# A change to a kernel

A Trainium2 kernel in raw Bass. Each change is traced through the code before it is run; then its result is given, and at the end why.

## The inputs

From the reference program:

~~~python
D_MODEL = 1024
BATCH = 1
SEQ = 512
DEPTH = 2
HEAD_DIM = 64
ROPE_THETA = 10000.0
BLOCK = 128
NORM_EPS = 1e-6
NEG_INF = -1e30
DA_HEADS = D_MODEL // (2 * HEAD_DIM)
DA_QK = DA_HEADS * 2 * HEAD_DIM
DA_V = DA_HEADS * 2 * HEAD_DIM
WINDOW = 128
SW_HEADS = D_MODEL // HEAD_DIM
SW_KV_HEADS = 4
SW_GROUP = SW_HEADS // SW_KV_HEADS
FFN_HIDDEN = ((8 * D_MODEL // 3 + 255) // 256) * 256
N_A = DEPTH // 2
N_B = DEPTH - N_A
GRID_W = 64
CTX_LEN = 256
A_WIDTH = 512
B_WIDTH = 512
A_CONV = 3
B_CONV = 31
AB_IN = 3 * A_WIDTH + 2 * B_WIDTH
AB_OUT = A_WIDTH + B_WIDTH
N_HEADS = 16
N_KV_HEADS = 4
Q_GROUP = N_HEADS // N_KV_HEADS
Q_W = N_HEADS * HEAD_DIM
KV_W = N_KV_HEADS * HEAD_DIM
D_FF = 2816
FFN_CONV = 3
EPS = 1e-6
NEG_INF_2 = -1e30
N_EVEN = (DEPTH + 1) // 2
N_ODD = DEPTH // 2
_drawn_inputs = setup_inputs
def setup_inputs(seed=0):
    out = dict(first_inputs(seed))
    for name, value in second_inputs(seed + 1).items():
        if name != "x":
            out[name + "_2"] = value
    return out
def setup_inputs(seed=0):
    import zlib
    import numpy as np
    out = dict(_drawn_inputs(seed))
    spreads = {}
    factors = {'ffn_norm': 3.273,
     'da_q_norm': 3.487,
     'da_k_norm': 3.353,
     'da_lambda': 3.36,
     'da_subln': 3.102,
     'kv_norm': 8.0,
     'k_norm': 8.0,
     'sw_q_norm': 8.0,
     'sw_sinks': 30.795,
     'ctx_2': 12.54,
     'norm_mix_2': 8.0,
     'norm_ffn_2': 64.0,
     'conv_b_bias_2': 200.0,
     'ln_b_gain_2': 200.0,
     'ln_b_bias_2': 200.0,
     'sinks_2': 8.0,
     'final_norm_2': 24.229,
     'c_ctx_2': 3.214,
     'conv_b_2': 6.582,
     'w_qkv_2': 2.681,
     'w_o_2': 2.706}
    for name, (base, spread) in spreads.items():
        noise = np.random.default_rng([zlib.crc32(name.encode()), seed]).standard_normal(out[name].shape)
        drawn = base * np.exp(spread * noise) if base else spread * noise
        out[name] = __import__('jax').numpy.asarray(drawn.astype(out[name].dtype))
    for name, factor in factors.items():
        out[name] = (out[name] * factor).astype(out[name].dtype)
    return out
~~~

## The kernel

This version passes the check below. Parts that the changes do not touch are left out, as marked.

~~~python
import math
import numpy as np
import concourse.bass as bass
from concourse import mybir
from contextlib import ExitStack
F32 = mybir.dt.float32
F32R = mybir.dt.float32r
BF16 = mybir.dt.bfloat16
I32 = mybir.dt.int32
ALU = mybir.AluOpType
ACT = mybir.ActivationFunctionType
AX = mybir.AxisListType.X
P = 128
D = 1024
KT_D = D // P
SEQ = 512
CTX = 256
ALL = SEQ + CTX
HD = 64
EPS = 1e-6
NEG = -1e30
F_TILES = 22
F_PARTS = [8, 8, 6]
# ... lines 24 to 29 stand in the diff
            ("ln_gain", 4), ("ln_bias", 4), ("conv_ffn0", 132), ("conv_ffn1", 132), ("subln", 1)]
ROW_COLS = [("da_qk_norm", 256), ("sw_q_norm", 64), ("k_norm", 64), ("da_lambda", 256),
            ("sinks1", 16), ("sinks2", 16), ("inv_freq", 32)]
def offsets(cols):
# ... lines 34 to 40 left out
def make_plan():
    stages = []
    n = dict(block=0, lin=0, tile=0, gate=0, conv=0, norm=0, hset=0, rms=0, ht=0)
    loads = [0, 0, 0, 0]
    def add(kind, blocks, **kw):
        st = dict(kind=kind, nb=blocks, loads0=list(loads), **{key + "0": v for key, v in n.items()}, **kw)
        n["block"] += blocks
        if kind == "heads":
            loads[0] += blocks
        elif kind in ("kv", "q"):
# ... lines 51 to 56 left out
        n["tile"] += {"ffn": blocks // 2, "cffn": blocks // 2, "mix_b": blocks}.get(kind, 0)
        n["gate"] += {"ffn": blocks // 2, "cffn": blocks // 2, "mix_a": blocks // 2, "mix_c": blocks // 2}.get(kind, 0)
        n["conv"] += blocks if kind == "cffn" else 0
        if kind == "resid":
# ... lines 61 to 64 left out
        if stages[-1]["kind"] == "norm" and stages[-1].get("late"):
            st["late"] = stages[-1]
        stages.append(st)
    def norm(**kw):
        stages.append(dict(kind="norm", lin0=n["lin"], norm0=n["norm"], hset0=n["hset"], rms0=n["rms"], ht0=n["ht"], **kw))
# ... lines 70 to 73 left out
    def ffn(up_kind, layer, toks, tag, next_toks, gates=None, feed=None):
# ... lines 75 to 88 left out
        for part, tiles in enumerate(F_PARTS):
            last = part == len(F_PARTS) - 1
            add(up_kind, 2 * tiles, k=KT_D, toks=toks, w=f"{tag}up{layer}_{part}", src="H", layer=layer, t0=t0,
                mod=mod_of(tiles // 2, 3))
            add("resid", KT_D, k=tiles, toks=toks, w=f"{tag}down{layer}_{part}", src=src, gates=gates,
                squares=next_toks if last else 0, feed=feed if last else None, mod=None if last else mod_of(2, 4))
            t0 += tiles
    norm(toks=SEQ, late=True)
    add("heads", 8, w="da_qkv")
    add("resid", KT_D, k=KT_D, toks=SEQ, w="da_wo", src="O", gates=None, squares=SEQ, ready=7)
    norm(gain="ffn_norm0", toks=SEQ)
    ffn("ffn", 0, SEQ, "f", SEQ, feed="none")
    norm(toks=SEQ, late=True)
    add("kv", 2, w="sw_kv", tag="a", ctx=False, wgain="kv_norm")
    add("q", 4, w="sw_q", tag="a", ctx=False, wgain="attn_norm1")
    add("resid", KT_D, k=KT_D, toks=SEQ, w="sw_wo", src="O", gates=None, squares=SEQ)
    norm(gain="ffn_norm1", toks=SEQ)
    ffn("ffn", 1, SEQ, "f", ALL)
    norm(gain=(0, 0), toks=ALL)
    add("mix_c", 8, k=KT_D, toks=ALL, w="in_c", src="H")
    add("mix_a", 8, k=KT_D, toks=ALL, w="in_a", src="H")
    add("mix_b", 4, k=KT_D, toks=ALL, w="in_b", src="H")
    layernorm = dict(kind="layernorm", lin0=n["lin"], tile0=n["tile"])
# ... lines 112 to 120 left out
    add("resid", KT_D, k=KT_D, toks=SEQ, w="g_wo", src="O", gates=(1, 16), squares=SEQ)
    norm(gain=(1, 1), toks=SEQ)
    ffn("cffn", 1, SEQ, "c", SEQ, gates=(1, 40))
    norm(gain="final_norm", toks=SEQ, final=True)
    ring = [st for st in stages if "nb" in st]
    for st, after in zip(ring, ring[1:] + [None]):
        st["after"] = after
    for st, before in zip(ring, [None] + ring[:-1]):
        st["before"] = before
    return stages
def trig_split(period):
    parts, rest = [], period
    for _ in range(2):
# ... lines 134 to 138 left out
def program(nc, dram, out):
    stages = make_plan()
    stack = ExitStack()
    with stack:
        def sbuf(name, shape, dt=F32, where=stack):
            return where.enter_context(nc.sbuf_tensor(name, shape, dt))
        def sem(name):
            return stack.enter_context(nc.semaphore(name))
# ... lines 147 to 175 left out
        sw_vb = sbuf("sw_vb", [P, 2, 13 * HD])
# ... lines 177 to 181 left out
        def layout(*items):
            at = ExitStack()
            got = [sbuf(name, shape, dt, at) for name, shape, dt in items]
            at.close()
            return got
        hx_hi, hx_lo, hc_hi, hc_lo, a_hi, a_lo = layout(
# ... lines 188 to 196 stand in the diff
        mod_w = [mod_w[:, 0, :], mod_w[:, 1, :], mod_w[:, 2, :], mod_w3[:]]
        mod_out = [wk[:, :, 512:768], mod_out[:].rearrange("p (a n) -> p a n", a=4)]
        _, da_qk, da_v, da_T, o_hi, o_lo, da_osb, da_tab_c, da_tab_s, da_osq, da_aT = layout(
            ("da_gap", [P, 8 * D], F32), ("da_qk", [P, 4, 256], F32), ("da_v", [P, 2, 4, P], F32),
            ("da_T", [P, 2, D], F32), ("o_hi", [P, KT_D, SEQ], F32R), ("o_lo", [P, KT_D, SEQ], F32R),
            ("da_osb", [P, 4, P], F32), ("da_tab_c", [P, 4, 4, HD], F32), ("da_tab_s", [P, 4, 4, HD], F32),
            ("da_osq", [P, 4 * P], F32), ("da_aT", [P, D], F32))
        _, sw_t, sw_dup, sw_qa, sw_qb, sw_osb, sw_invb, sw_raw, _, sw_k, sw_pt = layout(
# ... lines 205 to 208 left out
        _, kv_tmp, _, sw_sq = layout(
            ("kv_gap", [P, 8 * D], F32), ("kv_tmp", [P, 4 * D], F32), ("kv_gap2", [P, 8 * D], F32),
            ("sw_sq", [P, 4, ALL], F32))
        _, second_raw = layout(("second_gap", [P, 16 * D], F32), ("second_raw", [P, 3 * D], F32))
# ... lines 213 to 216 left out
        _, sw_va = layout(("va_gap", [P, 12 * D], F32), ("sw_va", [P, 2, 4 * D], F32))
# ... lines 218 to 222 left out
        def ps_of(st, s, a=0, b=ALL):
            if st["toks"] == SEQ:
# ... lines 225 to 231 left out
        s_ev = sem("psum_evacuated")
        s_gate = sem("gate_ready")
        s_ahi = sem("a_hi_ready")
        s_a = sem("a_ready")
# ... lines 236 to 247 left out
        s_whi0 = sem("first_w_hi_ready")
        s_wlo0 = sem("first_w_lo_ready")
        s_hhi = sem("h_hi_ready")
        s_h = sem("h_ready")
# ... lines 252 to 257 stand in the diff
        s_ctx = sem("context_loaded")
        s_cact = sem("c_act_ready")
        s_modl = [sem(f"mod_loaded{u}") for u in range(4)]
        s_modd = sem("mod_summed")
        s_trig = sem("trig_args_ready")
        s_trigd = sem("trig_done")
        s_ln = {k: sem(f"ln_{k}") for k in ("conv", "mu", "cent", "sq", "ss", "ms", "pw", "rb", "t", "s")}
# ... lines 265 to 268 left out
        s_da = {k: sem(f"da_{k}") for k in names}
        sw_names = ("kpj", "ktr", "pj", "trq", "sc", "tre", "av", "spr",
                    "kpe", "khi", "pje", "rot", "qhi", "ex", "ete", "invb", "ohi", "sinke",
                    "krms", "krope", "klo", "rms", "rope", "qlo", "mx", "sinkx", "inv", "vzero", "invw", "osb", "olo", "kpr", "pr", "whi")
# ... lines 273 to 278 stand in the diff
                         if st.get("mod") and st["mod"]["layer"] == 0 and u < st["mod"]["per"]) for u in range(4)]
        MOD_TILES = 48
        def padded(q):
            return u_pad[:, q, :] if q < 3 else wk[:, 1, :]
        def segs(toks):
            return [(0, SEQ, 0)] + ([(SEQ, ALL, 1)] if toks == ALL else [])
        def vcol(name, i=0):
            o = VEC[name][0]
            return vec[:, o + i:o + i + 1]
# ... lines 288 to 290 left out
        def gain_of(st, kt, c):
# ... lines 292 to 294 left out
            return vcol(st["gain"], kt)
# ... lines 296 to 304 left out
        def span(st, p, x):
            n = P * len(key_tiles(st, p // 2 % 4))
            if st["ctx"]:
                end = 512 * (2 + 2 * x) + CTX
# ... lines 309 to 334 left out
        def v_cols(j, g, x):
            at = HD * (2 * j + 1 - x)
            return (sw_va if g < 2 else sw_vb)[:, g % 2, at:at + P]
# ... lines 338 to 341 left out
        def slot_of(st, b):
            if st["kind"] == "heads":
                return 3 * D, 0, 3 * D * (b % 2), 0
            if st["kind"] in ("kv", "q"):
                return 2 * D, 2 * D * (b % 2), 3 * D * (b % 2), 2 * (b % 2)
            return st["k"] * P, D * (b % 4), D * (b % 4), b % 4
        def loads_of(st, b, grp=None):
            per = {"heads": 1, "kv": 2, "q": 2}.get(st["kind"], 4)
# ... lines 350 to 353 left out
        def _(sp):
# ... lines 355 to 357 left out
            for k in range(KT_D):
                sp.dma_start(X[:, k, 0:SEQ], dram["x"][:, k, :]).then_inc(s_xk[k], 16)
# ... lines 360 to 373 left out
            def load(st, b, bi, wait, ncol_src=None):
                n, raw, _, idx = slot_of(st, b)
# ... lines 376 to 378 left out
            for st in stages:
# ... lines 380 to 383 left out
                if st["kind"] == "heads":
                    with sp.Fori(2, nb) as i:
                        load(st, 0, i, i + b0)
                    sp.dma_start(X[:, :, SEQ:ALL], dram["ctx"]).then_inc(s_ctx, 16)
                elif st["kind"] in ("kv", "q"):
                    for b in range(nb):
                        same = prev["kind"] in ("kv", "q")
                        load(st, b, b, b0 + b - 1 if same or b >= 2 else b0)
                else:
                    linear = prev is not None and prev["kind"] not in ("heads", "kv", "q")
# ... lines 394 to 413 left out
                    elif nb > 4:
                        with sp.Fori(1, nb // 4) as i:
                            loads_of_group(i)
            for kt in range(KT_D):
                sp.wait_ge(s_ht, 8 * stages[-1]["ht0"] + kt + 1)
                sp.dma_start(out[:, kt, :], X[:, kt, 0:SEQ]).then_inc(s_out, 16)
            sp.wait_ge(s_out, 16 * KT_D)
        @block.gpsimd
        def _(pool):
# ... lines 423 to 473 left out
            angles()
            head_gains()
            head_table(0)
            head_table(1)
# ... lines 478 to 483 stand in the diff
                    for n in range(7):
                        if n < 2:
                            head_table(n + 2)
                        root(8 + 4 * (n % 2), 12 + 4 * (n % 2), s_da["rms"], n + 1, s_da["pr"])
# ... lines 488 to 496 left out
                elif st["kind"] == "kv" and st["tag"] == "a":
                    for t in range(4):
                        root(8 + 4 * (t % 2), 12 + 4 * (t % 2), s_swt["a"]["krms"], t + 1, s_swt["a"]["kpr"])
                elif st["kind"] == "q":
# ... lines 501 to 512 left out
        def _(act):
            act.wait_ge(s_const, 1)
            act.activation(ratio[:, 2:3], ones[:, 0:1], ACT.Copy)
# ... lines 516 to 522 left out
            for k in range(KT_D):
                act.wait_ge(s_xk[k], 16 if k < 2 else 32)
                act.activation(hx_hi[:, k, :], X[:, k, 0:SEQ], ACT.Copy, scale=vcol("attn_norm0", k)).then_inc(s_hhi, 1)
# ... lines 526 to 528 left out
                act.activation(w_hi[:, cols], w_raw[:, cols], ACT.Copy).then_inc(s_whi0 if k < KT_D - 1 else s_hi, 1)
                if k >= 3:
                    act.wait_ge(s_acc, k - 1 if k > 3 else 2)
                act.activation(wk[:, SQ_SLOT[k % 3], 0:SEQ], X[:, k, 0:SEQ], ACT.Square).then_inc(s_sq, 1)
# ... lines 533 to 536 left out
            for part in range(3):
                act.activation(w_hi[:, 3 * D + D * part:4 * D + D * part], second_raw[:, D * part:D * part + D], ACT.Copy)\
                   .then_inc(s_whi0 if part < 2 else s_hi, 1)
            act.drain()
            def constants():
# ... lines 542 to 544 left out
                act.activation(ident_b[:], ident[:], ACT.Copy)
                act.activation(masks_b[:], masks[:], ACT.Copy).then_inc(s_constb, 1)
            def split(st, b, bi, grp=None):
# ... lines 548 to 551 left out
                back = 1 if st["kind"] in wide or (isinstance(bi, int) and bi < 2 and st["before"]["kind"] in wide) else 3
                if st["kind"] not in wide and isinstance(bi, int) and bi < 2 and st["before"]["kind"] == "heads":
# ... lines 554 to 556 left out
                if st.get("wgain"):
                    for k in range(KT_D):
                        r = act.activation(w_hi[:, off + 256 * k:off + 256 * (k + 1)], w_raw[:, raw + 256 * k:raw + 256 * (k + 1)],
                                           ACT.Copy, scale=vcol(st["wgain"], k))
                else:
                    r = act.activation(w_hi[:, off:off + n], w_raw[:, raw:raw + n], ACT.Copy)
                r.then_inc(s_hi, 1)
                act.drain()
            def linear(st, evac):
# ... lines 566 to 574 left out
                if st["before"]["kind"] in ("heads", "kv", "q"):
# ... lines 576 to 581 left out
                elif nb == 8:
# ... lines 583 to 586 left out
                for s in range(4):
                    if s < 1:
                        ahead(s, g)
                    elif st["after"] is not None:
                        nxt = st["after"]
                        if nxt["kind"] in ("heads", "kv", "q"):
# ... lines 593 to 597 left out
            def evac_resid(st):
                if st["squares"] == ALL:
                    act.wait_ge(s_ctx, 16)
                def f(b, s, i):
# ... lines 602 to 604 left out
                    act.wait_ge(s_ev, b + (st["lin0"] + 5))
                    if st["feed"]:
                        gain = vcol(st["feed"], b) if st["feed"] != "none" else 1.0
                        act.activation(hx_hi[:, b, :], X[:, b, 0:n], ACT.Copy, scale=gain).then_inc(s_hhi, 1)
# ... lines 609 to 611 left out
            def evac_ffn(st):
                toks = st["toks"]
                def f(b, s, i):
# ... lines 615 to 620 left out
                    else:
                        act.wait_ge(s_ev, b + (st["lin0"] + 5))
                        act.activation(o_hi[:, q, 0:toks], wk[:, 2 + s // 2, 0:toks], ACT.Copy).then_inc(s_ahi, 1)
                        act.drain()
                return f
            def evac_cffn(st):
                toks = st["toks"]
                base = VEC[f"conv_ffn{st['layer']}"][0]
                def f(b, s, i):
# ... lines 630 to 633 left out
                    act.activation(wk[:, s, 0:toks], ps_of(st, s, 0, toks), ACT.Copy,
                                   scale=vec[:, bass.ds(b + col, 1)]).then_inc(s_ctap, 1)
                    act.drain()
                    if s % 2 == 1:
                        act.wait_ge(s_ev, b + (st["lin0"] + 5))
                        act.activation(wk[:, s, 0:toks], wk[:, s, 0:toks], ACT.Silu).then_inc(s_gate, 1)
                        act.drain()
                        act.wait_ge(s_val, q + (st["conv0"] // 2 + 1))
# ... lines 642 to 647 stand in the diff
                        act.wait_ge(s_mm, b + (st["block0"] + 1))
# ... lines 649 to 654 stand in the diff
                    act.wait_ge(s_ev, b + (st["lin0"] + 5))
                    act.activation(a_hi[:, b, :], wk[:, 2 * (s % 2), 0:ALL], ACT.Copy).then_inc(s_ahi, 1)
                    act.drain()
                return f
            def evac_mix_c(st):
                def f(b, s, i):
                    if s % 2 == 1:
                        act.wait_ge(s_mm, b + (st["block0"] + 1))
# ... lines 663 to 668 stand in the diff
                    act.wait_ge(s_ln["cent"], j + 1)
                    if j >= 2:
                        act.wait_ge(s_ln["ss"], j - 1)
                    act.activation(wk[:, j % 2, 0:ALL], conv_out[:, j, :], ACT.Square).then_inc(s_ln["sq"], 1)
                    act.drain()
                for j in range(4):
                    act.wait_ge(s_ln["t"], j + 1)
                    act.activation(wk[:, 2 + j % 2, 0:ALL], wk[:, j % 2, 0:ALL], ACT.Silu,
                                   bias=vcol("ln_bias", j)).then_inc(s_ln["s"], 1)
                    act.drain()
                    act.activation(a_hi[:, 4 + j, :], wk[:, 2 + j % 2, 0:ALL], ACT.Copy).then_inc(s_ahi, 1)
                    act.drain()
            def norm(st):
                for kt in range(KT_D):
                    act.wait_ge(s_ht, 8 * st["ht0"] + kt + 1)
                    for a, b, c in segs(st["toks"]):
                        dst = (hc_hi if c else hx_hi)[:, kt, :]
                        if isinstance(st["gain"], tuple):
                            r = act.activation(dst, wk[:, kt % 2, a:b], ACT.Identity, bias=shift_of(st, kt, c))
                        else:
                            r = act.activation(dst, wk[:, kt % 2, a:b], ACT.Copy)
                    r.then_inc(s_hhi, 1)
                    act.drain()
            def heads(st):
                S = s_da
                def evac_proj(n, t, par, first=False):
                    bank = t if first else t % 2
                    root = tok_r[:, t:t + 1]
                    act.wait_ge(S["pj"], n + 1)
                    if first and t == 0:
                        act.wait_ge(s_pw, 1)
                    act.activation(da_qk[:, t, :], pb[:, bank, 0:256], ACT.Copy, scale=root)
                    if not (isinstance(n, int) and n < 2):
                        act.wait_ge(S["rms"], n - 1)
                    act.activation(work[:, 2048 + 256 * (t % 2):2304 + 256 * (t % 2)], pb[:, bank, 0:256], ACT.Square,
                                   scale=root)
                    if t == 0 and not (isinstance(n, int) and n < 8):
                        act.wait_ge(S["av"], n - 4)
                    act.activation(da_v[:, par, t, :], pb[:, bank, 256:384], ACT.Copy, scale=root).then_inc(S["pje"], 1)
                def turned(n, t, par):
                    act.wait_ge(S["trq"], n + 1)
                    act.activation(da_T[:, par, :].rearrange("p (c n) -> p c n", c=2)[:, :, t * P:(t + 1) * P],
                                   pb[:, 6, 0:256].rearrange("p (c n) -> p c n", c=2), ACT.Copy).then_inc(S["qte"], 1)
                def weights(j, i):
# ... lines 713 to 715 left out
                    act.activation(da_aT[:, 512 * (i % 2):512 * (i % 2) + (i + 1) * P],
                                   pb[:, 4 + i % 2, 0:(i + 1) * P], ACT.Copy).then_inc(S["ate"], 1)
                def outputs_high(h):
                    act.wait_ge(S["otr"], h + 1)
                    act.activation(o_hi[:, h, :], pb[:, 6, :], ACT.Copy, scale=sub_gain[:, 0:1]).then_inc(S["ohi"], 1)
# ... lines 721 to 724 left out
                def refill(h, par, part):
# ... lines 726 to 729 left out
                    act.activation(w_hi[:, cols], w_raw[:, D * part:D * (part + 1)], ACT.Copy)\
                       .then_inc(s_hi if part == 2 else S["whi"], 1)
                def slot(h, par, i, first=False, more=True, new=True):
                    j = 4 * h + i
                    for c in range(2):
                        u = 2 * i + c
                        act.wait_ge(S["mx"], 8 * h + (u + 1))
                        act.activation(work[:, 1024 * (i % 2) + 512 * c:1024 * (i % 2) + 512 * c + (i + 1) * P],
                                       pb[:, 2 + c, 0:(i + 1) * P], ACT.Exp, bias=neg_max[:, u:u + 1],
                                       accum_out=row_sum[:, u:u + 1]).then_inc(S["ex"], 1)
                    if not (first and i == 0):
                        weights(j - 1, (i - 1) % 4)
                    if i == 1 and not first:
# ... lines 743 to 745 left out
                    if i == 3 and not first:
# ... lines 747 to 751 left out
                    elif more:
                        turned(j + 3, i - 1, 1 - par)
                evac_proj(0, 0, 0, first=True)
                evac_proj(1, 1, 0, first=True)
                constants()
                evac_proj(2, 2, 0, first=True)
                evac_proj(3, 3, 0, first=True)
                for t in range(3):
                    turned(t, t, 0)
                for i in range(4):
                    slot(0, 0, i, first=True)
# ... lines 763 to 777 left out
            def kv(st):
                S = s_swt[st["tag"]]
                nt = 6 if st["ctx"] else 4
                def turned(t):
                    act.wait_ge(S["ktr"], t + 1)
                    act.activation(sw_k[:, :, t * P:(t + 1) * P],
                                   pb[:, 4 + t % 2, :].rearrange("p (g n) -> p g n", g=4), ACT.Copy).then_inc(S["khi"], 1)
# ... lines 785 to 790 left out
                for n in range(2 * nt):
# ... lines 792 to 796 left out
                    if n < nt:
                        if n >= 2:
                            act.wait_ge(S["krope"], n - 1)
                        act.activation(kv_buf(st, 512 + 256 * (n % 2), 768 + 256 * (n % 2)), pb[:, n % 2, 0:256], ACT.Copy,
                                       scale=root(t))
                        act.drain()
                        r = act.activation(kv_buf(st, 1024 + 256 * (n % 2), 1280 + 256 * (n % 2)), pb[:, n % 2, 0:256],
                                           ACT.Square, scale=root(t))
                    else:
                        at = HD * (2 * t + 1)
                        act.activation(sw_va[:, :, at:at + HD], pb[:, n % 2, 0:P].rearrange("p (g f) -> p g f", g=2), ACT.Copy,
                                       scale=root(t))
                        r = act.activation(sw_vb[:, :, at:at + HD],
                                           pb[:, n % 2, P:2 * P].rearrange("p (g f) -> p g f", g=2), ACT.Copy,
                                           scale=root(t))
# ... lines 812 to 817 left out
            def swa(st):
                S = s_swt[st["tag"]]
                def evac_proj(m):
# ... lines 821 to 824 left out
                    r = act.activation(sw_raw[:, m % 2, :], pb[:, 0, 0:256], ACT.Copy, scale=root)
                    if not st["ctx"]:
                        r = act.activation(sw_sq[:, m % 2, SEQ:ALL], pb[:, 0, 0:256], ACT.Square, scale=root)
                    r.then_inc(S["pje"], 1)
                    act.drain()
                def turned(m):
                    act.wait_ge(S["trq"], m + 1)
                    act.activation(sw_qa[:, m % 2, :], pb[:, turn_bank(st, "q", m), :], ACT.Copy).then_inc(S["qhi"], 1)
                    act.drain()
                def exps(p, x):
# ... lines 835 to 840 left out
                    r = act.activation(work[:, e:e + (w1 - w0)], psum[:, w0:w1], ACT.Exp, bias=neg_max[:, col:col + 1],
                                       scale=root, accum_out=row_sum[:, col:col + 1])
# ... lines 843 to 845 left out
                def weights(p, c):
# ... lines 847 to 851 left out
                    act.activation(sw_pt[:, n % 2, 0:w], pb[:, turn_bank(st, "e", n), 0:w], ACT.Copy)\
# ... lines 853 to 858 left out
                def spread_out(m):
# ... lines 860 to 862 left out
                    act.activation(sw_invb[:], pb[:, 5, 256:512], ACT.Copy).then_inc(S["invb"], 1)
                    act.drain()
                def outs(m):
                    g, t = m // 4, m % 4
                    act.wait_ge(S["osb"], m + 1)
                    act.activation(o_hi[:, 2 * g:2 * g + 2, t * P:(t + 1) * P],
                                   sw_osb[:].rearrange("p (a n) -> p a n", a=2), ACT.Copy).then_inc(S["ohi"], 1)
                    act.drain()
                def refill(b, part):
# ... lines 872 to 875 left out
                    if st.get("wgain"):
                        for k in range(4 * part, 4 * part + 4):
                            r = act.activation(w_hi[:, off + 256 * k:off + 256 * (k + 1)],
                                               w_raw[:, raw + 256 * k:raw + 256 * (k + 1)], ACT.Copy, scale=vcol(st["wgain"], k))
                    else:
                        r = act.activation(w_hi[:, off + D * part:off + D * (part + 1)],
                                           w_raw[:, raw + D * part:raw + D * (part + 1)], ACT.Copy)
# ... lines 883 to 915 left out
            for st in stages:
                k = st["kind"]
# ... lines 918 to 920 left out
                elif k == "heads":
                    heads(st)
                elif k == "kv":
                    kv(st)
                elif k == "q":
                    swa(st)
                elif k == "layernorm":
                    layernorm(st)
                else:
                    linear(st, {"resid": evac_resid, "ffn": evac_ffn, "cffn": evac_cffn, "mix_a": evac_mix_a,
                                "mix_b": evac_mix_b, "mix_c": evac_mix_c}[k](st))
        @block.vector
        def _(dve):
# ... lines 934 to 941 left out
            dve.memset(ratio[:, 0:1], 0.0).then_inc(s_ev, 4)
# ... lines 943 to 950 left out
            def add_first(k):
                dve.wait_ge(s_sq, k + 1)
                if k == 1:
                    dve.scalar_tensor_tensor(wk[:, 2, 0:SEQ], wk[:, SQ_SLOT[0], 0:SEQ], 1.0, wk[:, SQ_SLOT[1], 0:SEQ],
                                             ALU.mult, ALU.add).then_inc(s_acc, 2)
                else:
                    dve.scalar_tensor_tensor(wk[:, 2, 0:SEQ], wk[:, 2, 0:SEQ], 1.0, wk[:, SQ_SLOT[k % 3], 0:SEQ],
# ... lines 958 to 967 left out
            for k in range(KT_D):
                dve.wait_ge(s_hhi, k + 1)
                dve.scalar_tensor_tensor(hx_lo[:, k, :], X[:, k, 0:SEQ], vcol("attn_norm0", k), hx_hi[:, k, :].bitcast(F32),
# ... lines 971 to 1030 left out
            def low_weights(st, off, raw, k):
                cols = slice(off + 256 * k, off + 256 * (k + 1))
                return dve.scalar_tensor_tensor(w_lo[:, cols], w_raw[:, raw + 256 * k:raw + 256 * (k + 1)],
                                                vcol(st["wgain"], k), w_hi[:, cols].bitcast(F32), ALU.mult, ALU.subtract)
            def linear(st, evac):
# ... lines 1036 to 1052 left out
                if st["before"]["kind"] in ("heads", "kv", "q"):
# ... lines 1054 to 1060 left out
                elif nb == 8:
# ... lines 1062 to 1066 left out
                for s in range(4):
                    if s < 1:
                        ahead(s, g)
                    elif st["after"] is not None:
                        nxt = st["after"]
                        if nxt["kind"] in ("heads", "kv", "q"):
# ... lines 1073 to 1078 left out
            def evac_resid(st):
# ... lines 1080 to 1085 left out
                def f(b, s, i):
                    dve.wait_ge(s_mm, b + (st["block0"] + 1))
                    for a, e, c in segs(toks):
# ... lines 1089 to 1094 left out
                    r.then_inc(s_ev, 1)
# ... lines 1096 to 1098 left out
                    elif st["squares"]:
# ... lines 1100 to 1109 left out
                def feed(b):
                    dve.wait_ge(s_hhi, st["feed0"] + b + 1)
                    hi = hx_hi[:, b, :].bitcast(F32)
                    if st["feed"] == "none":
                        r = dve.tensor_tensor(hx_lo[:, b, :], X[:, b, 0:SEQ], hi, ALU.subtract)
                    else:
                        r = dve.scalar_tensor_tensor(hx_lo[:, b, :], X[:, b, 0:SEQ], vcol(st["feed"], b), hi,
# ... lines 1117 to 1127 left out
            def evac_ffn(st):
                toks = st["toks"]
                def f(b, s, i):
# ... lines 1131 to 1135 left out
                    dve.tensor_tensor(wk[:, 2 + s // 2, 0:toks], ps_of(st, s, 0, toks), wk[:, s // 2, 0:toks],
                                      ALU.mult).then_inc(s_ev, 2)
# ... lines 1138 to 1140 left out
            def neighbours(dst, src, prev, nxt, toks, last=None):
                for a, e, _ in segs(toks):
                    dve.scalar_tensor_tensor(dst[:, a + 1:e], src(a, e - 1), prev, dst[:, a + 1:e], ALU.mult, ALU.add)
                dve.drain()
                for a, e, _ in segs(toks):
                    r = dve.scalar_tensor_tensor(dst[:, a:e - 1], src(a + 1, e), nxt, dst[:, a:e - 1],
                                                 ALU.mult, ALU.add)
                if last is not None:
                    r.then_inc(last, 1)
                dve.drain()
            def evac_cffn(st):
                toks = st["toks"]
                base = VEC[f"conv_ffn{st['layer']}"][0] + 2 * st["t0"]
                def f(b, s, i):
                    q = 2 * i + s // 2
                    dve.wait_ge(s_ctap, b + (st["conv0"] + 1))
                    neighbours(wk[:, s, :], lambda a, e: ps_of(st, s, a, e), vec[:, bass.ds(b + base, 1)],
                               vec[:, bass.ds(b + (base + 88), 1)], toks, s_ev)
                    if s % 2 == 1:
                        dve.wait_ge(s_gate, q + (st["gate0"] + 1))
                        dve.tensor_tensor(wk[:, s - 1, 0:toks], wk[:, s, 0:toks], wk[:, s - 1, 0:toks],
                                          ALU.mult).then_inc(s_val, 1)
                        dve.drain()
# ... lines 1164 to 1175 stand in the diff
                        dve.scalar_tensor_tensor(acc, u[:, j:j + n], w, acc, ALU.mult, ALU.add)
                    else:
                        for a, e, c in segs(ALL):
                            o = HALO * c
                            r = dve.scalar_tensor_tensor(conv_out[:, q, a:e], u[:, j + o + a:j + o + e], w,
                                                         wk[:, 3, o + a:o + e], ALU.mult, ALU.add)
                        r.then_inc(s_ln["conv"], 1)
                    dve.drain()
            def evac_mix_c(st):
                for q in range(4):
                    dve.memset(padded(q)[:, 0:U_COLS], 0.0)
                    dve.drain()
                def f(b, s, i):
                    if s % 2 == 1:
                        q = b // 2
                        dve.wait_ge(s_mm, b + (st["block0"] + 1))
                        dve.wait_ge(s_gate, q + (st["gate0"] + 1))
                        for a, e, c in segs(ALL):
                            o = HALO + HALO * c
                            r = dve.tensor_tensor(padded(q)[:, o + a:o + e], ps_lin(s - 1, a, e), wk[:, 0, a:e], ALU.mult)
# ... lines 1196 to 1202 stand in the diff
                def f(b, s, i):
                    if s % 2 == 1:
                        q = b // 2
                        m = wk[:, 2, :]
                        dve.wait_ge(s_mm, b + (st["block0"] + 1))
                        dve.wait_ge(s_gate, q + (st["gate0"] + 1))
                        dve.tensor_tensor(m[:, 0:ALL], ps_lin(s), wk[:, 0, 0:ALL], ALU.mult).then_inc(s_ev, 2)
                        dve.drain()
                        dve.tensor_scalar(conv_a[:, q, :], m[:, 0:ALL], vec[:, bass.ds(q + (base + 4), 1)], None, ALU.mult)
# ... lines 1212 to 1218 stand in the diff
                    t = wk[:, 2 * (s % 2), 0:ALL]
# ... lines 1220 to 1228 stand in the diff
                for j in range(4):
                    dve.scalar_tensor_tensor(conv_out[:, j, :], ps_lin(2), -1.0 / 512, conv_out[:, j, :],
                                             ALU.mult, ALU.add).then_inc(s_ln["cent"], 1)
                    dve.drain()
                dve.wait_ge(s_ln["ss"], 4)
                dve.tensor_scalar(tok_ms[:, 0:6], ps_lin(3, ALL, ALL + 6), 1.0 / 512, EPS, ALU.mult, ALU.add)\
                   .then_inc(s_ln["ms"], 1)
                dve.drain()
                dve.wait_ge(s_ln["rb"], 1)
                for j in range(5):
                    if j < 4:
                        dve.scalar_tensor_tensor(wk[:, j % 2, 0:ALL], conv_out[:, j, :], vcol("ln_gain", j), ps_lin(3),
                                                 ALU.mult, ALU.mult).then_inc(s_ln["t"], 1)
# ... lines 1242 to 1244 left out
            def norm(st):
# ... lines 1246 to 1251 left out
                if st.get("final"):
                    for kt in range(KT_D):
                        dve.scalar_tensor_tensor(X[:, kt, 0:SEQ], X[:, kt, 0:SEQ], gain_of(st, kt, 0), ps_lin(3, 0, SEQ),
# ... lines 1255 to 1258 left out
                def low(kt):
                    dve.wait_ge(s_hhi, 8 * st["hset0"] + kt + 1)
                    for a, b, c in segs(toks):
# ... lines 1262 to 1270 left out
                for kt in range(KT_D):
                    for a, b, c in segs(toks):
# ... lines 1273 to 1295 left out
            def heads(st):
# ... lines 1297 to 1350 left out
                def slot(h, par, i, first=False, more=True, new=True):
# ... lines 1352 to 1358 left out
                    if i == 1 and not first:
                        outputs(h - 1, 1 - par)
                    if i == 2 and not first:
# ... lines 1362 to 1364 left out
                    elif more:
                        rope(j + 3, i - 1)
                    combine(h, par, i)
                    if i == 1 and not first:
# ... lines 1369 to 1371 left out
                    if i == 3 and not first:
# ... lines 1373 to 1381 left out
                dve.tensor_scalar(sub_gain[:], vcol("subln"), 1.0 - LAMBDA_INIT, None, ALU.mult)
                dve.drain()
                for i in range(4):
                    slot(0, 0, i, first=True)
# ... lines 1386 to 1401 left out
            def kv(st):
# ... lines 1403 to 1406 left out
                dve.memset(sw_vb[:], 0.0).then_inc(S["vzero"], 1)
# ... lines 1408 to 1425 left out
                for t in range(nt):
# ... lines 1427 to 1446 left out
                    elif t < 4:
# ... lines 1448 to 1462 left out
            def swa(st):
                S = s_swt[st["tag"]]
                t1, t2 = sw_t[:, 0, :], sw_t[:, 1, :]
                def rotated(m):
# ... lines 1467 to 1470 left out
                    else:
                        if m >= 4:
                            dve.wait_ge(S["ex"], 2 * m - 6)
                        mean_squares(sw_sq[:, m % 2, SEQ:ALL].rearrange("p (n f) -> p n f", n=4),
# ... lines 1475 to 1535 left out
                def low_outs(m):
                    g, t = m // 4, m % 4
                    dve.wait_ge(S["ohi"], m + 1)
                    dst = (slice(None), slice(2 * g, 2 * g + 2), slice(t * P, (t + 1) * P))
                    dve.tensor_tensor(o_lo[dst], sw_osb[:].rearrange("p (a n) -> p a n", a=2),
                                      o_hi[dst].bitcast(F32), ALU.subtract).then_inc(S["olo"], 1)
# ... lines 1542 to 1585 left out
            for st in stages:
                k = st["kind"]
# ... lines 1588 to 1591 left out
                elif k == "heads":
                    heads(st)
                elif k == "kv":
                    kv(st)
                elif k == "q":
                    swa(st)
                elif k == "layernorm":
                    layernorm(st)
                else:
                    linear(st, {"resid": evac_resid, "ffn": evac_ffn, "cffn": evac_cffn, "mix_a": evac_mix_a,
                                "mix_b": evac_mix_b, "mix_c": evac_mix_c}[k](st))
        @block.tensor
        def _(pe):
# ... lines 1605 to 1617 left out
            def sum_squares(st):
                pe.wait_ge(s_acc, 8 * st["rms0"] + 8)
                pe.wait_ge(s_ev, st["lin0"] + 4)
# ... lines 1621 to 1626 left out
            def layernorm(st):
                pair(st["after"], 0, 4)
                pe.wait_ge(s_ln["conv"], 4)
                pe.wait_ge(s_ev, st["lin0"] + 4)
# ... lines 1631 to 1633 left out
                r.then_inc(s_ln["mu"], 1)
                for j in range(4):
                    pe.wait_ge(s_ln["sq"], j + 1)
# ... lines 1637 to 1639 left out
                    r.then_inc(s_ln["ss"], 1)
                pe.wait_ge(s_ln["pw"], 1)
# ... lines 1642 to 1647 left out
            def start(st, b):
                pe.wait_ge(s_lo, b + (st["block0"] + 1))
                pe.wait_ge(s_ev, b + (st["lin0"] + 1))
# ... lines 1651 to 1692 left out
            def heads(st):
                S = s_da
                def project(n, t, par, h):
# ... lines 1696 to 1699 left out
                    for k in range(KT_D):
                        off = 3 * D * par + 384 * k
                        xh, xl = h_tile(k, t)
                        dst = pb[:, t % 2, 0:384]
# ... lines 1704 to 1773 left out
                for k in range(KT_D):
# ... lines 1775 to 1780 left out
                    for t in range(4):
                        xh, xl = h_tile(k, t)
                        dst = pb[:, t, 0:384]
# ... lines 1784 to 1855 left out
            def swa(st):
                S = s_swt[st["tag"]]
                nt = 6 if st["ctx"] else 4
                def project(m, k0=0, k1=KT_D):
# ... lines 1860 to 1864 left out
                    for k in range(k0, k1):
# ... lines 1866 to 1869 left out
                        dst = pb[:, 0, 0:256]
# ... lines 1871 to 1937 left out
                def values(p, c):
                    m, g = p // 2, p // 8
                    tiles = key_tiles(st, m % 4)
# ... lines 1941 to 2002 left out
def kernel(**inputs):
# ... lines 2004 to 2008 left out
    def blocks(w, tiles, k0=0, k=KT_D):
# ... lines 2010 to 2044 left out
    scale = np.float32(HD ** -0.5)
# ... lines 2046 to 2081 left out
~~~

## The check

Each version is built for the chip and then run in the instruction-level simulator with its race detector on. The run must end, and the outputs must be finite and agree with the reference within bounds. A version can fail by a data race, a semaphore race, a deadlock, NaN or inf, wrong values, a read of memory that it has not written, or a refusal by the build. The simulator fills memory that was never written with NaN and refuses most reads of bytes that still belong to an earlier tile.

## Change 1, to the kernel above

~~~diff
--- before.py
+++ after.py
@@ -24,6 +24,10 @@
 LAMBDA_INIT = 0.8 - 0.6 * math.exp(-0.3 * 0)
 HALO = 15
 U_COLS = HALO + SEQ + HALO + CTX + HALO
+TAPS = 31
+TAP_COLS = SEQ + HALO + CTX
+SUM_TILE = 1
+TAP_BUFS = 4
 VEC_COLS = [("attn_norm0", 8), ("attn_norm1", 8), ("ffn_norm0", 8), ("ffn_norm1", 8), ("kv_norm", 8),
             ("mix_norm0", 8), ("mix_norm1", 8), ("cffn_norm0", 8), ("cffn_norm1", 8), ("final_norm", 8),
             ("b_mod", 96), ("conv_a", 12), ("conv_b", 124), ("conv_b_bias", 4),
@@ -188,9 +192,9 @@
             ("hx_hi", [P, KT_D, SEQ], F32R), ("hx_lo", [P, KT_D, SEQ], F32R),
             ("hc_hi", [P, KT_D, CTX], F32R), ("hc_lo", [P, KT_D, CTX], F32R),
             ("a_hi", [P, 8, ALL], F32R), ("a_lo", [P, 8, ALL], F32R))
-        _, conv_a, u_pad, _, conv_out = layout(
+        _, conv_a, u_pad, tap_prod, conv_out = layout(
             ("mix_gap", [P, 12 * D], F32), ("conv_a", [P, 4, ALL], F32), ("u_pad", [P, 3, 832], F32),
-            ("mix_gap2", [P, 6 * D - 3 * 832], F32), ("conv_out", [P, 4, ALL], F32))
+            ("tap_prod", [P, TAP_BUFS, 912], F32), ("conv_out", [P, 4, ALL], F32))
         _, mod_c, mod_w3, mod_out, _, mod_w = layout(
             ("mod_gap", [P, 8 * D], F32), ("mod_c", [P, 2, D], F32), ("mod_w3", [P, D], F32), ("mod_out", [P, D], F32),
             ("mod_gap2", [P, 8 * D], F32), ("mod_w", [P, 3, D], F32))
@@ -252,6 +256,8 @@
         s_ctap = sem("center_tap_ready")
         s_val = sem("gate_times_value")
         s_out = sem("out_stored")
+        s_tapp = sem("tap_product_ready")
+        s_taps = [sem(f"tap_added_to_sum{c}") for c in range(2)]
         s_const = sem("constants_ready")
         s_constb = sem("bf16_ready")
         s_cl = sem("c_loaded")
@@ -273,6 +279,10 @@
         only_a = ("krms", "kpr", "rms", "pr")
         s_swt = {t: {k: sem(f"sw{t}_{k}") for k in sw_names if t == "a" or k not in only_a}
                  for t in ("a", "b")}
+        def tap_sum(c):
+            return sw_vb[:, c, 0:TAP_COLS]
+        def taps_added(j):
+            return 16 * (j // 2)
         LOADS_IN = 4
         SQ_SLOT = (0, 1, 3)
         LOADS_MOD = [sum(-(-(st["mod"]["count"] - u) // st["mod"]["per"]) for st in stages
@@ -478,6 +488,13 @@
             for st in stages:
                 if st["kind"] == "norm":
                     root(0, st["toks"] // P, s_ms, st["rms0"] + 1, s_pw)
+                elif st["kind"] == "mix_a":
+                    for j in range(2, TAPS):
+                        pool.wait_ge(s_tapp, j + 1)
+                        if j >= 4:
+                            pool.wait_ge(s_taps[j % 2], taps_added(j - 2))
+                        pool.dma_start(tap_sum(j % 2), tap_prod[:, j % TAP_BUFS, 0:TAP_COLS], accum_op=ALU.add)\
+                            .then_inc(s_taps[j % 2], 16)
                 elif st["kind"] == "layernorm":
                     root(0, 6, s_ln["ms"], 1, s_ln["pw"])
                 elif st["kind"] == "heads":
@@ -642,6 +659,19 @@
                         act.activation(a_hi[:, q, 0:toks], wk[:, s - 1, 0:toks], ACT.Copy).then_inc(s_ahi, 1)
                         act.drain()
                 return f
+            def tap_products(first, last):
+                u = padded(SUM_TILE)
+                for j in range(first, min(last, TAPS)):
+                    w = vcol("conv_b", TAPS * SUM_TILE + j)
+                    if j >= 2 + TAP_BUFS:
+                        act.wait_ge(s_taps[j % 2], taps_added(j - TAP_BUFS))
+                    dst = tap_sum(j) if j < 2 else tap_prod[:, j % TAP_BUFS, 0:TAP_COLS]
+                    if j == 0:
+                        act.activation(dst, u[:, j:j + TAP_COLS], ACT.Identity, scale=w, bias=vcol("conv_b_bias", SUM_TILE))\
+                           .then_inc(s_tapp, 1)
+                    else:
+                        act.activation(dst, u[:, j:j + TAP_COLS], ACT.Copy, scale=w).then_inc(s_tapp, 1)
+                    act.drain()
             def evac_mix_a(st):
                 def f(b, s, i):
                     if s % 2 == 0:
@@ -649,6 +679,7 @@
                         act.wait_ge(s_ev, b + (st["lin0"] + 4))
                         act.activation(wk[:, 0, 0:ALL], ps_lin(s), ACT.Copy).then_inc(s_gate, 1)
                         act.drain()
+                    tap_products(12 + 3 * b, 15 + 3 * b)
                 return f
             def evac_mix_b(st):
                 def f(b, s, i):
@@ -663,6 +694,11 @@
                         act.wait_ge(s_ev, b + (st["lin0"] + 3))
                         act.activation(wk[:, 0, 0:ALL], ps_lin(s), ACT.Sigmoid).then_inc(s_gate, 1)
                         act.drain()
+                    if b == 2 * SUM_TILE + 2:
+                        act.wait_ge(s_ev, st["lin0"] + 2 * SUM_TILE + 6)
+                    if b >= 2 * SUM_TILE + 2:
+                        first = 3 * (b - 2 * SUM_TILE - 2)
+                        tap_products(first, first + 3)
                 return f
             def layernorm(st):
                 for j in range(4):
@@ -1164,12 +1200,13 @@
                         low_part(q, wk[:, s - 1, 0:toks], toks, q + (st["tile0"] + 1))
                 return f
             def conv_taps(first, last):
-                n = SEQ + HALO + CTX
+                n = TAP_COLS
                 acc = wk[:, 3, 0:n]
+                tiles = [q for q in range(4) if q != SUM_TILE]
                 for tap in range(first, last):
-                    q, j = tap // 31, tap % 31
+                    q, j = tiles[tap // TAPS], tap % TAPS
                     u = padded(q)
-                    w = vcol("conv_b", tap)
+                    w = vcol("conv_b", TAPS * q + j)
                     if j == 0:
                         dve.tensor_scalar(acc, u[:, 0:n], w, vcol("conv_b_bias", q), ALU.mult, ALU.add)
                     elif j < 30:
@@ -1196,7 +1233,7 @@
                         r.then_inc(s_ev, 2)
                         dve.drain()
                     if b:
-                        conv_taps(7 * (b - 1), 7 * b)
+                        conv_taps(6 * (b - 1), 6 * b)
                 return f
             def evac_mix_a(st):
                 base = VEC["conv_a"][0]
@@ -1212,7 +1249,7 @@
                         dve.drain()
                         neighbours(conv_a[:, q, :], lambda a, e: m[:, a:e], vec[:, bass.ds(q + base, 1)],
                                    vec[:, bass.ds(q + (base + 8), 1)], ALL)
-                    conv_taps(49 + 6 * b, 55 + 6 * b)
+                    conv_taps(42 + 9 * b // 2, 42 + 9 * (b + 1) // 2)
                 return f
             def evac_mix_b(st):
                 def f(b, s, i):
@@ -1220,9 +1257,18 @@
                     dve.wait_ge(s_mm, b + (st["block0"] + 1))
                     dve.tensor_tensor(t, ps_lin(s), conv_a[:, b, :], ALU.mult).then_inc(s_ev, 1)
                     dve.drain()
+                    if b == 0:
+                        for c in range(2):
+                            dve.wait_ge(s_taps[c], taps_added(TAPS - 1 - c))
+                        for a, e, c in segs(ALL):
+                            o = HALO * c
+                            r = dve.tensor_tensor(conv_out[:, SUM_TILE, a:e], tap_sum(0)[:, o + a:o + e],
+                                                  tap_sum(1)[:, o + a:o + e], ALU.add)
+                        r.then_inc(s_ln["conv"], 1)
+                        dve.drain()
                     low_part(b, t, ALL, b + (st["tile0"] + 1))
                     dve.drain()
-                    conv_taps(97 + 7 * b, min(104 + 7 * b, 124))
+                    conv_taps(78 + 4 * b, min(82 + 4 * b, 93))
                 return f
             def layernorm(st):
                 dve.wait_ge(s_ln["mu"], 1)
~~~

### Trace

1. Hunks in order.
- Constants: TAPS=31, TAP_COLS=512+15+256=783, SUM_TILE=1, TAP_BUFS=4.
- Layout: `mix_gap2` becomes `tap_prod` [P,4,912].
- Semaphores `s_tapp` and `s_taps[0..1]`; helpers `tap_sum` (over `sw_vb`) and `taps_added`.
- Pool, stage mix_a: 29 accumulating DMAs from `tap_prod` into `tap_sum`.
- ACT: `tap_products`, called from mix_a (every b) and mix_c (b>=4).
- DVE: `conv_taps` skips tile 1, with new ranges in mix_c, mix_a and mix_b; at mix_b b=0 the two sums are added into `conv_out[:,1]`.

2. Layout. The old gap was 6144-2496=3648 floats and the new buffer is 4*912=3648, so `conv_out` stays at 21D. `tap_prod` covers floats 17856..21504. By the first layout, `a_hi` is 12D..18D and `a_lo` 18D..24D, so `tap_prod` lies over the end of `a_hi` tile 7 and over `a_lo` tiles 0..3. `mod_w` at 20D..23D overlaps too. No space grows.

3. Does something else still use those bytes at the first product? ACT writes `tap_prod` first at j=2, in mix_c b=4, after waiting for `lin0+8` on `s_ev`, which DVE raises only after mix_c matmuls. PE matmuls complete in program order (the Trainium skill, TensorE page), so the down-projection reads of `o_hi`/`o_lo`, of which `o_lo` lies over the same bytes, are over. The modulation of both layers is summed on DVE before `norm(gain=(0, 0))`, which precedes mix_c, and the mix stages carry no `mod`. Closed on the printed lines.

4. `sw_vb` is [P,2,13*64=832]; 0:783 fits. Its earlier reader is PE in the first `swa`, ordered as in step 3. Does the second attention rely on its zeros surviving? `dve.memset(sw_vb[:], 0.0).then_inc(S["vzero"], 1)` stands at the body level of `kv`, and `vzero` exists for tag b because it is not in `only_a`. It is zeroed again, by DVE, after DVE's own read of the sums. Lines 177 to 181 are left out; no printed line aliases `sw_vb`.

5. Source of the products: `padded(1)` is `u_pad[:,1,:]`, 832 wide. DVE zeroes it when mix_c begins and fills it at b=3 with `r.then_inc(s_ev, 2)`. `s_ev` starts 4 above `lin0`: after b=1 it is lin0+6, after b=3 lin0+8. ACT at b==4 waits for `lin0 + 2*1 + 6` = lin0+8, so the fill is complete. The last read is j=30, columns 30..813, exactly U_COLS, and all of those were zeroed or written.

6. Product schedule. mix_c b=4: j=0..2; b=5: 3..5; b=6: 6..8; b=7: 9..11. mix_a b=0: 12..14; b=3: 21..23; b=6: min(33,31) leaves j=30; b=7: nothing. Each j in 0..30 occurs once. Would `b` be a plain integer on ACT? The deciding lines of ACT's `linear` are left out; it has the same `elif nb == 8:` branch as DVE's, whose `range` over `b` already needs integers for these stages. The printed lines give no loop register here.

7. Semaphore counts. `taps_added(j)`=16*(j//2).
- Sum 0 receives j=2,4,...,30: the add of j brings it to 16*(j/2), 240 at j=30.
- Sum 1 receives j=3,...,29: 16 at j=3, 224 at j=29.
- Pool j=4 waits for sum 0 at 16; j=17 waits for sum 1 at `taps_added(15)`=112, which is the add of j=15 in full; j=30 waits for 224, the add of j=28.

So only one DMA per semaphore is in flight. The Trainium skill's DMA page warns that shared in-flight semaphores and unordered accumulates to the same bytes lose data; this full-increment wait meets both warnings.

8. Do product buffers get overwritten while a DMA reads them? ACT j=6 uses buffer 2, last used by j=2, and waits for `s_taps[0]` at 16. j=7 waits for `s_taps[1]` at 16, for j=3. j=17 waits for `taps_added(13)`=96, for buffer 1. j=30 waits for `taps_added(26)`=208. Buffers for j=2..5 are fresh. The first add waits for `s_tapp` at 3, which also covers j=0's seed; j=3 waits for 4, which covers j=1's seed. Both sums are written before accumulation.

9. Operand legality. The DMA is issued on Pool, fp32 on both sides, SBUF to SBUF, with accumulation, which that DMA page gives to SWDGE only. Rows are 783 elements, contiguous. ACT's Identity with [P,1] scale and bias is within what ACTIVATE takes. DVE's final add has both inputs starting on partition 0.

10. Deadlock? Pool enters the mix_a branch after the root for the preceding norm and then waits only on `s_tapp` and its own adds. ACT in mix_c b=6 waits on j=2's add, which needs nothing later. ACT's lin0+8 wait at mix_c b=4 has the shape of mix_a's own `b + lin0 + 4`; DVE's b=3 needs the gate ACT gave at b=3. DVE in mix_b b=0 waits for 240 and 224, which depend on ACT in mix_a b=6, and that depends only on DVE's mix_a evacuations. No cycle shows.

11. DVE taps over tiles [0,2,3], 93 in all. mix_c: b=1 runs 0..5, after tile 0 is filled at b=1. b=6 runs 30..35, so tile 2 begins at tap 31, after its fill at b=5; b=7 ends at 41. mix_a: 42+9b//2 gives 42..45 at b=0, 60..63 at b=4 and 73..77 at b=7. Tile 3 begins at 62, after its fill in mix_c b=7. mix_b: 78..81, 82..85, 86..89, 90..92. Nothing is skipped or doubled. `vcol("conv_b", 31*q+j)` is the old indexing, and ACT's `TAPS * SUM_TILE + j` agrees.

12. Final sum. With o=0 and o=15, `tap_sum` columns 0..512 and 527..783 match what the old last tap took from `wk[:, 3, o + a:o + e]`. The bias enters once, in j=0. `s_ln["conv"]` gets one increment each from tile 0, tile 2, the sum and tile 3, so PE's wait for 4 is met only with all in place.

13. Is `tap_prod` overwritten too early in mix_b? `low_part(0, ...)` writes `a_lo`, but it comes after both `s_taps` waits on DVE. ACT in mix_b writes `a_hi` tiles 0..3, 12D..15D, clear of it. `a_hi` tile 7 is written in layernorm after `s_ln["t"]`, which follows DVE's waits. `u_pad` is reused there by ACT, its own reader, after drains.

14. No fault was found. The riskiest new access is DVE's write of `a_lo` tile 0 over product buffers that DMAs read; `dve.wait_ge(s_taps[c], taps_added(TAPS - 1 - c))` closes it with 240 and 224. Three more semaphores and a different fp32 summation order should not matter. What remains is the unseen part of ACT's `linear` and unseen aliases. The forecast is a pass.

Verdict before the run: it passes the check (chance of passing: 86 in 100).

### Result

The version passed the check. It also gave the right result on a Trainium2 chip.

## Why change 1 passed

A near version failed with a data race:

~~~text
RaceCondition: Single-core race (core 0)
WRITE(a_lo) without proper synchronization with prior op READ(tap_prod) that updates tap_added_to_sum0 to 224, but this WRITE only waited on tap_added_to_sum0 >= 208. The prior op is SDMA packets on SWDGE queue 0 (qPoolDynamic) engines 0,1,2,3,4,5,6,7,8,9,10,11,12,13,14,15 (#26 on engine 0).
Prior Instruction I-1710 :  PL DMACopy wait:S[tap_added_to_sum0]>=208 out=[dt.float32@sw_vb_set:[[1664, 128], [1, 783]]] in=[dt.float32@tap_prod_set:[[3648, 128], [1, 783]]] queue=qPoolDynamic mode=Copy oob_is_err=True cce_op=AluOpType.add single_packet=False ant_dge_precooked=False  update:S[tap_added_to_sum0]+=16
[cut]
~~~

From that version to this one:

~~~diff
--- before.py
+++ after.py
@@ -1258,8 +1258,5 @@
                     dve.tensor_tensor(t, ps_lin(s), conv_a[:, b, :], ALU.mult).then_inc(s_ev, 1)
                     dve.drain()
-                    low_part(b, t, ALL, b + (st["tile0"] + 1))
-                    dve.drain()
-                    conv_taps(78 + 4 * b, min(82 + 4 * b, 93))
-                    if b == 3:
+                    if b == 0:
                         for c in range(2):
                             dve.wait_ge(s_taps[c], taps_added(TAPS - 1 - c))
@@ -1270,4 +1267,7 @@
                         r.then_inc(s_ln["conv"], 1)
                         dve.drain()
+                    low_part(b, t, ALL, b + (st["tile0"] + 1))
+                    dve.drain()
+                    conv_taps(78 + 4 * b, min(82 + 4 * b, 93))
                 return f
             def layernorm(st):
~~~

`tap_prod` occupies floats 17856 to 21504 of the shared layout and `a_lo` starts at 18432. Product buffer 0 therefore overlaps `a_lo` tile 0 at floats 18432 to 18639. The Pool DMA for j=28 reads buffer 0 and brings `tap_added_to_sum0` to `taps_added(30)` - 16 = 224.

In the passing version DVE, at `if b == 0:`, runs `dve.wait_ge(s_taps[c], taps_added(TAPS - 1 - c))`, that is 240 and 224. It does so before `low_part(b, t, ALL, ...)` writes `a_lo`. Every read of `tap_prod` has then ended.

The near version called `low_part` first and waited only at `if b == 3:`. Its message names the write of `a_lo` against the DMA that updates sum 0 to 224, with only 208 waited for. The 208 matches ACT's wait before product 30, `taps_added(26)`. It likely reached DVE through ACT's `s_hi` increment. The message does not name the writing instruction; `low_part` of b=0 is the likely one, since it is the first to write those floats.

The rule comes from the message and the skill's DMA page: only the full completion count shows that a DMA has finished with its bytes. Issue order on Pool and an earlier DMA's count do not.

The trace in hindsight. The forecast was right. Step 13 decided it, and step 14 named the pair that the near version's message shows, closed by 240 and 224.

Step 10 is false in "depends only on DVE's mix_a evacuations". ACT's `tap_products` in mix_a also waits on Pool's adds, for example 208 before j=30. Those adds wait only on earlier products and adds, so no cycle follows. Step 13 is incomplete in calling ACT the reader of `u_pad`: DVE's `conv_taps` reads its tiles 0 and 2 too, and ACT's layernorm writes of `a_hi` follow those reads through the wait on `s_ln["t"]`.

Steps 4 and 6 rested partly on left-out lines (aliases of `sw_vb`, ACT's `linear`), and step 3 on an inference about when the modulation buffers are done. The pass settles these doubts for the simulator, and the correct chip run agrees.

To carry over. When a new buffer is laid over a tensor that a later stage writes, find the writes that overlap it and check that each is ordered after the full counts of the DMAs that read the buffer, by its own engine's wait or through another engine's, and not only that the use of the DMA's result is.
